# A change to a kernel

A Trainium2 kernel in Tile. Each change is traced through the code before it is run; then its result is given, and at the end why.

## The inputs

From the reference program:

~~~python
D_MODEL = 1024
BATCH = 1
SEQ = 512
DEPTH = 2
GRID_W = 64
CTX_LEN = 256
MIX_WIDTH = D_MODEL
NA_HEADS = 6
NA_HEAD_DIM = 64
NA_WIDTH = NA_HEADS * NA_HEAD_DIM
NA_WIN_H = 8
NA_WIN_W = 16
NA_QBLOCK = 16
NA_STRIP = NA_QBLOCK + NA_WIN_W
DIFF_HEADS = 4
DIFF_QK_DIM = 48
DIFF_V_DIM = 2 * DIFF_QK_DIM
DIFF_WIDTH = DIFF_HEADS * DIFF_V_DIM
DIFF_QBLOCK = 128
ROPE_BASE = 10000.0
CONV_WIDTH = MIX_WIDTH - NA_WIDTH - DIFF_WIDTH
CONV_TAPS = 31
COL_SPLITS = (NA_WIDTH, NA_WIDTH, DIFF_WIDTH, DIFF_WIDTH,
              NA_WIDTH, NA_WIDTH, DIFF_WIDTH, DIFF_WIDTH,
              CONV_WIDTH, CONV_WIDTH, CONV_WIDTH)
IN_COLS = 4 * NA_WIDTH + 4 * DIFF_WIDTH + 3 * CONV_WIDTH
EPS = 1e-6
NEG_INF = -1e30
CHUNK = 64
NORM_EPS = 1e-6
FFN_HALF = 0.5
D_FF = 2816
A_HEAD_DIM = 64
A_WIDTH = D_MODEL // 2
A_HEADS = A_WIDTH // A_HEAD_DIM
W_LORA = 64
A_LORA = 64
G_LORA = 128
GN_EPS = 64e-5
A_PROJ = 3 * A_WIDTH + W_LORA + A_LORA + G_LORA
B_WIDTH = D_MODEL // 2
B_BLOCKS = 8
def setup_inputs(seed=0):
    out = dict(first_inputs(seed))
    for name, value in second_inputs(seed + 1).items():
        if name != "x":
            out[name + "_2"] = value
    return out
def setup_inputs(seed=0):
    import zlib
    import numpy as np
    out = dict(_drawn_inputs(seed))
    spreads = {}
    factors = {'na_rpb': 8.0,
     'diff_lq1': 3.847,
     'diff_lk1': 3.18,
     'conv_b': 3.907,
     'conv_ln_b': 6.978,
     'l0_k_k_2': 34.151,
     'l0_k_a_2': 4.872,
     'l0_lnx_b_2': 5.23,
     'l0_gate_a_b_2': 8.0,
     'l0_gate_x_b_2': 8.0,
     'l0_ffn2_post_g_2': 3.397,
     'l1_ffn1_post_g_2': 3.596,
     'l1_ffn2_pre_g_2': 3.256,
     'l1_ffn2_post_g_2': 4.622,
     'l1_mix_post_g_2': 3.031}
    for name, (base, spread) in spreads.items():
        noise = np.random.default_rng([zlib.crc32(name.encode()), seed]).standard_normal(out[name].shape)
        drawn = base * np.exp(spread * noise) if base else spread * noise
        out[name] = __import__('jax').numpy.asarray(drawn.astype(out[name].dtype))
    for name, factor in factors.items():
        out[name] = (out[name] * factor).astype(out[name].dtype)
    return out
~~~

## The kernel

This version passes the check below. Parts that the changes do not touch are left out, as marked.

~~~python
import math
from collections import deque
from contextlib import ExitStack
from itertools import chain, islice
import numpy as np
import concourse.bass as bass
import concourse.tile as tile
from concourse import mybir
F32 = mybir.dt.float32
F32R = mybir.dt.float32r
BF16 = mybir.dt.bfloat16
I32 = mybir.dt.int32
# ... lines 13 to 15 left out
PSUM = bass.MemoryType.PSUM
D = 1024
T = 512
TC = 256
FF = 2816
NT = 4
KC = 8
NEG = -1e30
NBLK = ((0, 2), (0, 3), (1, 4), (2, 4))
NB0 = (0, 2, 5, 8)
def pack_feat(w):
    K, N = w.shape
    return w.reshape(K // 128, 128, N // 128, 128).transpose(2, 1, 0, 3).reshape(N // 128, 128, K)
def pack_tok(w, kcs):
    K, N = w.shape
# ... lines 31 to 66 left out
def na_bias(rpb):
# ... lines 68 to 71 left out
    for b, (lo, hi) in enumerate(NBLK):
        for kb in range(lo, hi):
            qc = b * 16 + np.arange(16)
            kc = kb * 16 + np.arange(16)
            st = np.clip(qc - 8, 0, 48)
            ok = (kc[None, :] >= st[:, None]) & (kc[None, :] < st[:, None] + 16)
            dc = np.clip(kc[None, :] - qc[:, None] + 15, 0, 30)
# ... lines 79 to 96 left out
        self.parts, self.at, self.n = [], {}, 0
    def add(self, name, a):
        self.at[name] = (self.n, self.n + a.shape[1])
# ... lines 100 to 109 left out
def layout(inp):
    i = {k: np.asarray(v) for k, v in inp.items()}
    f32 = np.float32
    A = {'x': perm_tokens(i['x'][0]), 'ctx': i['ctx'][0]}
# ... lines 114 to 135 left out
    before = (p[None, :] < p[:, None]).astype(f32)
# ... lines 137 to 179 left out
    A = {n: np.ascontiguousarray(a) for n, a in A.items()}
# ... lines 181 to 206 left out
class Kern:
# ... lines 208 to 215 left out
        self.two, self.acc_es = None, ExitStack()
# ... lines 217 to 222 left out
        self.ident = self.k('ident')
# ... lines 224 to 227 left out
        self.plan, self.ready, self.flip = deque(), deque(), 0
# ... lines 229 to 236 left out
    def mm(self):
        return self.mmp.tile([128, 512], F32, name="mm", tag="mm")
    def gm(self):
        return self.mmp.tile([128, 512], F32, name="gm", tag="gm")
    def bank(self):
        self.flip ^= 1
        return self.mm() if self.flip else self.gm()
# ... lines 244 to 275 left out
    def wform(self, name, i, part, extra):
        nc, H = self.nc, 512
# ... lines 278 to 317 left out
    def rsqrt(self, ss, scale, eps, w=1, floor=None, pool=None):
# ... lines 319 to 342 left out
    def row(self, name, q=None):
# ... lines 344 to 351 left out
    def pre_g(self, x, t, g, nat=False):
# ... lines 353 to 361 left out
        for hf, p in enumerate(ps):
            k0 = hf * 4
            if nat:
                pv = p.rearrange("p (k r c) -> p k r c", k=4, r=8)
                ho = hh[:, k0:k0 + 4, :].rearrange("p k (r b c) -> p k r b c", r=8, b=4)[:, :, :, t, :]
                lo = hl[:, k0:k0 + 4, :].rearrange("p k (r b c) -> p k r b c", r=8, b=4)[:, :, :, t, :]
            else:
                pv = p.rearrange("p (k c) -> p k c", k=4)
# ... lines 370 to 385 left out
        nc.scalar.activation(xn, x, AF.Copy, scale=r)
# ... lines 387 to 397 left out
    def first_start(self, tiles, m):
        nc = self.nc
        fl = Filler()
        with self.tc.tile_pool(name="fs", bufs=1) as fs, self.tc.tile_pool(name="fw", bufs=8) as self.raws:
# ... lines 402 to 430 left out
            def apply(half):
                for k in range(half * 4, half * 4 + 4):
                    for i, hh, hl, cs in ((0, self.hh, self.hl, slice(0, T)), (1, self.ch, self.cl, slice(T, T + TC))):
                        h, A, B = hT[:, k, cs], m[:, i, 8 + k:9 + k], m[:, i, k:k + 1]
# ... lines 435 to 459 left out
    def gemm_tok_g(self, src, base, nk, streams, done, late0=2):
        nc = self.nc
        ch = out_chunks(nk)
# ... lines 463 to 504 left out
    def post_done(self, xs, g, half, next_pre, part, store=None):
        nc = self.nc
        st, last, old = {}, [iter(())], [iter(())]
# ... lines 508 to 570 left out
        pr = fp.tile([128, 3, 256], F32, name="pr", tag="pr", bufs=2)[:, 0:2].rearrange("p a n -> p (a n)")
# ... lines 572 to 579 left out
    def hidden_fast(self, get, fp, tp, t, ah, al):
# ... lines 581 to 584 left out
        z = fp.tile([128, 3, 256], F32, name="pr", tag="pr", bufs=2)
        p1 = tp.tile([128, 1, 256], F32, name="p1", tag="p1", bufs=2)
# ... lines 587 to 607 left out
        pr = z[:, 1:3].rearrange("p a n -> p (a n)")
# ... lines 609 to 657 left out
    def mods(self, l, m, groups):
        nc = self.nc
        cv = self.cvec.rearrange("p k s t -> p k (s t)")
        for n in groups:
            g = MOD[n]
            p = self.gm()
            for c in range(4):
                w = self.get(f'w_mod{l}', n * 4 + c)
                for wi in range(2 if w[1] is not None else 1):
                    for k in range(2):
                        cc = cv if w[1] is not None else self.cfull
# ... lines 669 to 687 left out
    def gate_row(self, m, i, l, tag):
# ... lines 689 to 691 left out
        for hf in range(2):
            p = self.mm()
            for k in range(4):
                c = 16 + hf * 4 + k
                nc.tensor.matmul(p[:, k * 128:(k + 1) * 128], m[:, i, c:c + 1].to_broadcast([128, 128]), self.ident, start=True, stop=True)
            nc.vector.tensor_tensor(g[:, hf * 512:(hf + 1) * 512], r[:, hf * 512:(hf + 1) * 512], p, ALU.mult)
        return g
    def first_proj_tok(self, name, upd, evac, mod=None):
# ... lines 700 to 703 left out
        for c in range(4):
            w = self.get(name, c)
            for t, p in enumerate(ps):
                hx = (self.hh, self.hl) if t < 4 else (self.ch, self.cl)
# ... lines 708 to 714 left out
            if mod:
                l, m, n = mod
                w = self.get(f'w_mod{l}', n * 4 + c)
                q = self.mm()
# ... lines 719 to 721 left out
                nc.scalar.copy(self.mrow4[c * 32:c * 32 + 4], q[0:4])
                if c == 3:
                    self.mod_columns(l, m, MOD[n], self.mrow4, self.mm())
            yield
    def first_proj_feat(self, name, i, upd, evac):
# ... lines 727 to 729 left out
        evac(p, slice(0, T))
        yield 24 * 216
        if upd:
            p = self.gm()[:, :TC]
            self.gemm_feat(p, w, self.ch, self.cl)
            evac(p, slice(T, T + TC))
# ... lines 736 to 751 left out
    def first_layer(self, l, qk, xcs, m, mnext):
# ... lines 753 to 758 left out
        with self.tc.tile_pool(name=f"ap{l}", bufs=1) as ap:
# ... lines 760 to 795 left out
            for i in range(2):
                wa, wb = self.get(f'cv_a{l}', i), self.get(f'cv_b{l}', i)
                for n, z, y in zs:
                    hx = (self.hh, self.hl) if n == T else (self.ch, self.cl)
                    pa, pb = self.gm()[:, :n], self.mm()[:, :n]
# ... lines 801 to 803 left out
                    nc.scalar.activation(th, pb, AF.Tanh, scale=0.5)
                    zo = z[:, i, 15:15 + n]
                    if n == T:
                        for b in range(4):
                            bs = slice(b * 128, (b + 1) * 128)
# ... lines 809 to 812 left out
            def conv():
                cw = self.v(f'conv_w{l}')
                for n, z, y in zs:
                    for i in range(2):
# ... lines 817 to 824 left out
                        nc.scalar.activation(o, o, AF.Identity, bias=self.v(f'conv_b{l}', i), scale=0.5)
                    nt = n // 128
                    st = ap.tile([128, 4, 6], F32, name="bst", tag="bst")
                    mv = ap.tile([128, 4, 2], F32, name="bmv", tag="bmv")
                    yn = z.rearrange("p i n -> p (i n)")[:, 0:2 * n].rearrange("p (t f) -> p t f", f=256)
                    pss = [self.mm() for _ in range(nt // 2)]
                    for t in range(nt):
                        p = pss[t // 2][:, (t % 2) * 256:(t % 2) * 256 + 256]
                        for i in range(2):
                            nc.tensor.transpose(p[:, i * 128:(i + 1) * 128], y[:, i, t * 128:(t + 1) * 128], self.ident)
                    for t in range(nt):
                        p = pss[t // 2][:, (t % 2) * 256:(t % 2) * 256 + 256]
                        nc.vector.bn_stats(st[:, t], p)
                        nc.vector.bn_aggr(mv[:, t], st[:, t])
# ... lines 839 to 843 left out
                    for i in range(2):
                        p = self.mm()
                        for t in range(nt):
                            nc.tensor.transpose(p[:, t * 128:(t + 1) * 128], yn[:, t, i * 128:(i + 1) * 128], self.ident)
                        sw = y[:, i]
                        nc.scalar.activation(sw, p[:, :n], AF.Silu, bias=self.v(f'conv_ln_b{l}', i), scale=self.v(f'conv_ln_g{l}', i))
# ... lines 850 to 856 left out
            def silu(g):
                def evac(p, cs):
                    nc.scalar.activation(g[:, cs], p, AF.Tanh, scale=0.5)
# ... lines 860 to 862 left out
            def roped(dst):
                def evac(t, p):
                    o = dst(t).rearrange("p (g n) -> p g n", g=8)[:, :, 0:48]
                    p8 = p.rearrange("p (g n) -> p g n", g=8)
                    if t >= 4:
                        nc.scalar.copy(o, p8)
                        return
                    t2 = eroom()[:, :384].rearrange("p (g n) -> p g n", g=8)
                    C = rope[:, t * 96:t * 96 + 48].unsqueeze(1).to_broadcast([128, 8, 48])
                    nc.vector.tensor_tensor(o, p8, C, ALU.mult)
                    for h in range(2):
                        for b in range(2):
                            c, d = h * 24 + b * 12, h * 24 + 12 - b * 12
                            S = rope[:, t * 96 + 48 + c:t * 96 + 60 + c].unsqueeze(1).to_broadcast([128, 8, 12])
                            nc.vector.tensor_tensor(t2[:, :, c:c + 12], p8[:, :, d:d + 12], S, ALU.mult)
# ... lines 878 to 882 left out
            def kparts(k, p, cs):
                for h in range(2):
                    r, o = slice(h * 64, h * 64 + 64), slice(64 - h * 64, 128 - h * 64)
                    nc.scalar.copy(k[r, h, cs], p[r])
                    nc.vector.tensor_tensor(k[o, h, cs], p[r], k[r, h, cs].bitcast(F32), ALU.subtract)
            def qparts(q, ql, p, cs, scale):
                part = int(cs.start >= T)
                q, ql, cs = q[part], ql[part], slice(cs.start - part * T, cs.stop - part * T)
                for h in range(2):
                    r, o = slice(h * 64, h * 64 + 64), slice(64 - h * 64, 128 - h * 64)
                    nc.scalar.activation(q[r, h, cs], p[r], AF.Copy, scale=scale)
                    nc.scalar.activation(q[o, h, cs], p[r], AF.Copy, scale=scale)
                    nc.vector.scalar_tensor_tensor(ql[r, h, cs], p[r], scale, q[r, h, cs].bitcast(F32), ALU.mult, ALU.subtract)
# ... lines 896 to 903 left out
            def scores(dst, op, h, t, cs):
                k, q, ql = op
                qs = slice(t % 4 * 128, t % 4 * 128 + 128)
                nc.tensor.matmul(dst, q[t // 4][:, h, qs], k[:, h, cs], start=True, stop=False)
                nc.tensor.matmul(dst, ql[t // 4][:, h, qs], k[:, h, cs], start=False, stop=True)
            class Diff:
                scale = 48 ** -0.5
# ... lines 911 to 914 left out
                def prep(s, h):
                    op = Diff.ops[h] = operands()
                    for src, ts, parts in ((lambda t: ktok[:, t], ((0, 4), (4, 6)), lambda p, cs: kparts(op[0], p, cs)),
                                           (lambda t: qtok[t], ((4, 6), (0, 4))[0 if upd else 1:], lambda p, cs: qparts(op[1], op[2], p, cs, 1.0))):
                        for t0, t1 in ts:
                            p = self.mm()
                            for t in range(t0, t1):
                                nc.tensor.transpose(p[:, (t - t0) * 128:(t - t0 + 1) * 128], src(t)[:, h * 128:(h + 1) * 128], self.ident)
                            parts(p[:, :(t1 - t0) * 128], slice(t0 * 128, t1 * 128))
                            yield
                def S(s):
                    s.s = []
                    for m in range(2):
                        z = self.acc().rearrange("p a n -> p (a n)")
                        for c0, c1 in ((0, 512), (512, 768)) if s.t < 4 else ((512, 768),):
                            scores(z[:, c0:c1], Diff.ops[s.h], m, s.t, slice(c0, c1))
                        s.s.append(z)
                def soft(s):
# ... lines 933 to 935 left out
                    for m in range(2):
                        nc.vector.tensor_reduce(mx[:, m:m + 1], s.s[m][:, k0:768], AX.X, ALU.max)
                        nc.vector.tensor_scalar(mx[:, m:m + 1], mx[:, m:m + 1], -s.scale, None, ALU.mult)
                    for m in range(2):
                        nc.scalar.activation(s.e[m][:, k0:768], s.s[m][:, k0:768], AF.Exp, bias=mx[:, m:m + 1], scale=s.scale, accum_out=sm[:, m:m + 1])
# ... lines 941 to 947 left out
                def tr(s):
                    s.w = troom(768).rearrange("p (b n) -> p b n", b=6)
                    for b0, b1 in ((0, 4), (4, 6)) if s.t < 4 else ((4, 6),):
                        p = self.mm()
                        for b in range(b0, b1):
                            nc.tensor.transpose(p[:, (b - b0) * 128:(b - b0 + 1) * 128], s.e[:, b * 128:(b + 1) * 128], self.ident)
                        nc.scalar.copy(s.w[:, b0:b1].rearrange("p b n -> p (b n)"), p[:, :(b1 - b0) * 128])
                def C(s):
                    p = self.mm()
# ... lines 957 to 960 left out
                    nc.scalar.activation(o, p[:, :96], AF.Copy, scale=s.r)
                    j = eroom()
                    nc.scalar.activation(j[:, :96], o, AF.Square, accum_out=dss[:, s.t * 4 + s.h:s.t * 4 + s.h + 1])
            class Local:
# ... lines 965 to 969 left out
                def S(s):
# ... lines 971 to 975 left out
                    for h in range(2):
                        z = self.acc().rearrange("p a n -> p (a n)")
                        if s.nl:
                            scores(z[:, 512 - s.nl:512], Local.ops[s.pr], h, s.t, slice(s.lo * 128, s.hi * 128))
                        scores(z[:, 512:768], Local.ops[s.pr], h, s.t, slice(512, 768))
                        s.s.append(z)
                def soft(s):
# ... lines 983 to 985 left out
                    for h in range(2):
                        z = s.s[h][:, 768 - n:768]
                        if s.nl:
                            nc.vector.tensor_tensor_reduce(out=s.e[h][:, :n], in0=z, in1=s.bias[:, h, 640 - n:640], op0=ALU.add, op1=ALU.max,
                                                           scale=1.0, scalar=NEG, accum_out=mx[:, h:h + 1])
# ... lines 991 to 1002 left out
                def tr(s):
                    s.w = troom(1280).rearrange("p (b h n) -> p b h n", b=5, h=2)
                    nb = s.hi - s.lo + 2
                    for b0 in range(0, nb, 2):
                        b1 = min(b0 + 2, nb)
                        p = self.mm()
                        for b in range(b0, b1):
                            for h in range(2):
                                c = ((b - b0) * 2 + h) * 128
                                nc.tensor.transpose(p[:, c:c + 128], s.e[h][:, b * 128:(b + 1) * 128], self.ident)
                        (nc.scalar.copy if b0 < 4 else nc.vector.tensor_copy)(s.w[:, b0:b1].rearrange("p b h n -> p (b h n)"), p[:, :(b1 - b0) * 256])
                def C(s):
                    p = self.mm()
# ... lines 1016 to 1019 left out
                    for h in range(2):
                        r = slice(h * 64, h * 64 + 64)
# ... lines 1022 to 1038 left out
            def diff_norm():
                r = self.rsqrt(dss, 1.0 / 96, 1e-6, nq * 4)
                for t in range(nq):
# ... lines 1042 to 1044 left out
                    p = self.mm()
                    for i in range(3):
                        nc.tensor.transpose(p[:, i * 128:(i + 1) * 128], qtok[t][:, i * 128:(i + 1) * 128], self.ident)
# ... lines 1048 to 1050 left out
            def collect(g, k, scale):
                for hh, hl, cs in [(self.hh, self.hl, slice(0, T))] + ([(self.ch, self.cl, slice(T, W))] if upd else []):
                    if scale == 1.0:
                        self.split(hh[:, k], hl[:, k], g[:, cs])
                    else:
                        nc.scalar.activation(hh[:, k], g[:, cs], AF.Copy, scale=scale)
                        nc.vector.scalar_tensor_tensor(hl[:, k], g[:, cs], scale, hh[:, k].bitcast(F32), ALU.mult, ALU.subtract)
# ... lines 1058 to 1070 left out
            for n, (nm, up, ev) in enumerate((('df_k', True, roped(lambda t: ktok[:, t])), ('df_q', upd, roped(lambda t: qtok[t])),
                               ('df_v', True, lambda t, p: nc.scalar.copy(vdf[:, t], p)),
                               ('na_v', True, lambda t, p: nc.scalar.copy(vna[:, t], p)))):
                for _ in self.first_proj_tok(f'{nm}{l}', up, ev, (1, mnext, n) if upd else (1, m, n + 2) if n > 1 else None):
# ... lines 1075 to 1086 left out
            def up(f, *args):
                with self.tc.high_priority(offset=0):
                    f(*args)
            for n, u in enumerate(units):
# ... lines 1091 to 1109 left out
                up(u.S)
                up(u.soft)
                if n:
                    up(units[n - 1].norm)
                if isinstance(u, Diff) and u.h < 3:
                    if n % nq == nq - pace['prep']:
                        pre = Diff.prep(None, u.h + 1)
                    up(next, pre, None)
                fl.run(pace['part'])
                if n >= LT:
                    up(units[n - LT].tr)
                fl.run(1 - pace['part'])
                if n >= LT:
                    up(units[n - LT].C)
# ... lines 1124 to 1137 left out
    def stick(self, sp, oh, ol, out):
        nc, a = self.nc, self.a
        zero = sp.tile([128, 1], F32, name="zero")
        nc.vector.memset(zero, 0.0)
        one, nought = nc.gpsimd.to_reg(1.0), nc.gpsimd.to_reg(0.0)
# ... lines 1143 to 1150 left out
        def qkv(pr):
            p = yield from proj('sv', pr)
            vf = sp.tile([128, T], F32, name="vf", tag="vf")
            nc.scalar.copy(vf, p)
            p = yield from proj('sk', pr)
            k = [sp.tile([128, T], F32R, name="k" + z, tag="k" + z, bufs=2) for z in 'hl']
            self.split(k[0], k[1], p)
            p = self.gm()
            for t in range(NT):
                nc.tensor.transpose(p[:, t * 128:(t + 1) * 128], vf[:, t * 128:(t + 1) * 128], self.ident)
            v = [sp.tile([128, T], F32R, name="v" + z, tag="v" + z, bufs=3) for z in 'hl']
# ... lines 1162 to 1164 left out
            q = [sp.tile([128, T], F32R, name="q" + z, tag="q" + z, bufs=2) for z in 'hl']
            self.split(q[0], q[1], p)
            ops[pr] = q, k, v
        class Unit:
            def __init__(s, pr, i):
                s.pr, s.i, s.n = pr, i, 128 * (i + 1)
            def S(s):
                q, k, _ = ops[s.pr]
                n, qs = s.n, slice(s.i * 128, (s.i + 1) * 128)
                z = self.acc()
                for x, y in ((0, 0), (0, 1), (1, 0)):
                    for h in range(2):
                        r = slice(h * 64, h * 64 + 64)
                        nc.tensor.matmul(z[:, h, :n], q[x][r, qs], k[y][r, :n], start=(x + y == 0), stop=(x == 1))
                b = s.b = sp.tile([128, 2, T], F32, name="b", tag="b", bufs=3)
                o = s.o = sp.tile([128, 2, T], F32, name="o", tag="o", bufs=2)
                nc.scalar.activation(o[:, :, :n], z[:, :, :n], AF.Sigmoid, scale=-0.125)
                nc.scalar.activation(b[:, :, :n], z[:, :, :n], AF.Sigmoid, scale=0.125)
                d = slice(n - 128, n)
# ... lines 1184 to 1186 left out
            def soft(s):
                b, o, n = s.b, s.o, s.n
                for h in range(2):
                    ro = o[:, h, :n][:, ::-1]
                    nc.vector.tensor_tensor_scan(ro, ro, zero.to_broadcast([128, n]), 1.0, ALU.mult, ALU.add)
                nc.vector.tensor_tensor(b[:, :, :n - 1], b[:, :, :n - 1], o[:, :, 1:n], ALU.mult)
            def tr(s, w):
                for k0 in range(0, s.i + 1, 2):
                    k1 = min(k0 + 2, s.i + 1)
                    p = self.mm()
                    for kb in range(k0, k1):
                        for h in range(2):
                            c = ((kb - k0) * 2 + h) * 128
                            nc.tensor.transpose(p[:, c:c + 128], s.b[:, h, kb * 128:(kb + 1) * 128], self.ident)
                    pv = p.rearrange("p (k h n) -> p k h n", k=2, h=2)[:, :k1 - k0]
                    self.split(w[0][:, k0:k1, :, s.i % 2], w[1][:, k0:k1, :, s.i % 2], pv)
        prm = lambda u: u.rearrange("p (b r c) -> p r b c", r=8, b=4)
        def C(pr, j, w):
# ... lines 1205 to 1207 left out
            for h in range(2):
                todo = [(kb, x, y) for kb in range(last + 1) for x, y in ((0, 0), (0, 1), (1, 0))]
                todo.append(todo.pop(2))
                for n, (kb, x, y) in enumerate(todo):
                    cs = slice(128 if kb == last else 0, 256)
                    m = w[y][:, kb, h].rearrange("p i n -> p (i n)")[:, cs]
                    nc.tensor.matmul(p[:, h, cs], v[x][:, kb * 128:(kb + 1) * 128], m, start=(n == 0), stop=(n == len(todo) - 1))
            for h in range(2):
                hs = slice(h * 64, h * 64 + 64)
                nat = p[hs, h].rearrange("p (r b c) -> p r b c", r=4, b=4)
                self.split(prm(oh[hs, pr])[:, 4 * j:4 * j + 4], prm(ol[hs, pr])[:, 4 * j:4 * j + 4], nat)
# ... lines 1219 to 1226 left out
        for n in range(len(units) + LAG):
            if n in (28, 32):
                fl.set(islice(out, 6), 6 * 1300, 4)
            if n < len(units):
                units[n].S()
# ... lines 1232 to 1234 left out
            if 0 <= n - 2 < len(units):
                u = units[n - 2]
                if u.i % 2:
                    w = [sp.tile([128, u.i + 1, 2, 2, 128], F32R, name=f"w{u.i}{z}", tag=f"w{u.i}{z}") for z in 'hl']
# ... lines 1239 to 1245 left out
    def even(self, sp, oh, ol, room, out):
# ... lines 1247 to 1257 left out
        ch = lambda u: u.rearrange("p (c n) -> p c n", c=8)
        H = [slice(0, 64), slice(64, 128)]
        omu = sp.tile([128, 14], F32, name="omu")
        nc.vector.tensor_scalar(omu, self.v('mu'), -1.0, 1.0, ALU.mult, ALU.add)
        hv = sp.tile([128, 5, 4], F32, name="hv")
        for j, n in enumerate(('w0', 'a0', 'k_a', 'gate_a_b', 'gate_x_b')):
            nc.vector.tensor_scalar(hv[:, j], self.v(n), 0.5, None, ALU.mult)
        lm = sp.tile([128, 4, 4], F32, name="lm")
# ... lines 1266 to 1271 left out
        sp2 = sp.tile([128, 2, 4], F32, name="sp2")
        nc.vector.tensor_scalar(sp2[:, 0], lm[:, 3], 2.0, None, ALU.mult)
        nc.vector.tensor_scalar(sp2[:, 1], lm[:, 3], -4.0, None, ALU.mult)
        def big(name, bufs=1):
            return sp.tile([128, T], F32, name=name, tag=name, bufs=bufs)
        def tmp(name):
            return sp.tile([128, T], F32, name="w", tag="w", bufs=5)
        def tmp2(name):
            return sp.tile([128, T], F32, name="u", tag="u", bufs=2)
# ... lines 1281 to 1286 left out
            return p
        def shifted(j, name):
            p = yield from proj(j)
            s_ = sp.tile([128, T + 1], F32, name="shl", tag="shl")
            nc.gpsimd.memset(s_[:, 0:1], 0.0)
            nc.scalar.activation(s_[:, 1:], p, AF.Copy, scale=self.v('mu', j))
            o = room[:, 2048 + ne:2560 + ne] if name == "glo" else big(name, 2 if name == 'v' else 1)
            nc.vector.scalar_tensor_tensor(o, p, omu[:, j:j + 1], s_[:, :T], ALU.mult, ALU.add)
            return o
        lora = yield_all(shifted(12, "lora"))
        nc.scalar.activation(lora[0:64], lora[0:64], AF.Tanh)
        glo = yield_all(shifted(13, "glo"))
        nc.scalar.activation(glo, glo, AF.Tanh, scale=0.5)
        nc.vector.tensor_scalar(glo, glo, 0.5, 0.5, ALU.mult, ALU.add)
        cdec = math.exp(-0.5)
        st = {}
        bvs = [big("bv0"), big("bv1"), room[:, 2560 + ne:3072 + ne]]
        def rkv(pr, n):
            st.setdefault(pr, {})[n] = yield from shifted('rkv'.index(n) * 4 + pr, n)
        def prep(pr, bank):
            s = st[pr]
            r, k, v = s['r'], s['k'], s['v']
            ps = slice(pr * 128, (pr + 1) * 128)
            pw = bank()
            nc.tensor.matmul(pw, wa2[0:64, ps], lora[0:64], start=True, stop=True)
            cs = tmp("cs")
            nc.scalar.activation(cs, pw, AF.Tanh, bias=hv[:, 0, pr:pr + 1], scale=0.5)
            pa = bank()
            nc.tensor.matmul(pa, wa2[64:128, ps], lora[64:128], start=True, stop=True)
            ta = tmp("ta")
            nc.scalar.activation(ta, pa, AF.Tanh, bias=hv[:, 1, pr:pr + 1], scale=0.5)
            sq = tmp("sq")
            nc.scalar.activation(sq, k, AF.Square, scale=self.v('k_k', pr))
            yield 1700
            nc.vector.tensor_scalar(cs, cs, 0.5, 0.5, ALU.mult, ALU.add)
            for g in (slice(0, 256), slice(256, 512)):
                nc.vector.tensor_tensor_scan(cs[:, g], E('run'), cs[:, g], 0.0, ALU.mult, ALU.add)
            Dx = sp.tile([128, 8, 65], F32, name="Dx", tag="Dx")
            nc.gpsimd.memset(Dx[:, :, 0:1], 1.0)
            nc.scalar.activation(Dx[:, :, 1:], ch(cs), AF.Exp, scale=-cdec)
            dc = s['dc'] = sp.tile([128, 8], F32, name="dc", tag="dc", bufs=2)
            nc.gpsimd.tensor_copy(dc, Dx[:, :, 64])
            Di = tmp("Di")
            nc.scalar.activation(Di, cs, AF.Exp, scale=cdec)
            pn = bank()
            for t in range(NT):
                nc.tensor.matmul(pn[:, t * 2:t * 2 + 2], sq[:, t * 128:(t + 1) * 128], E('head'), start=True, stop=True)
            nr = self.rsqrt(pn[:, 0:8], None, None, 8, floor=1e-24, pool=False)
            yield 1700
            pt = bank()
            for t in range(NT):
                nc.tensor.transpose(pt[0:2, t * 128:(t + 1) * 128], nr[:, t * 2:t * 2 + 2], self.ident)
            nT = tmp("nT")[0:2]
            nc.vector.tensor_copy(nT, pt[0:2])
            yield 900
            pk = bank()
            nc.tensor.matmul(pk, E('heads')[0:2, :], nT, start=True, stop=True)
# ... lines 1344 to 1354 stand in the diff
            nc.vector.scalar_tensor_tensor(be, be, 0.5, Di, ALU.mult, ALU.mult)
            kh = ta
            nc.vector.tensor_scalar(kh, ta, -1.0, hv[:, 2, pr:pr + 1], ALU.add, ALU.mult)
            nc.vector.scalar_tensor_tensor(kh, kh, 1.0, k, ALU.add, ALU.mult)
            yield 2000
            kt = sq
            nc.vector.tensor_tensor(kt, kh, Di, ALU.mult)
            nc.vector.scalar_tensor_tensor(kh, r, self.v('r_k', pr), kh, ALU.mult, ALU.mult)
            MTa = s['MTa'] = sp.tile([128, 8, 64], F32, name="MTa", tag="MTa")
# ... lines 1364 to 1378 stand in the diff
                d = tmp("d")[:, 0:256].rearrange("p (c n) -> p c n", c=4)
                nc.gpsimd.tensor_tensor(d, MTa[:, cs], E('diag').unsqueeze(1).to_broadcast([128, 4, 64]), ALU.mult)
# ... lines 1381 to 1391 stand in the diff
            bv = s['bv'] = bvs[pr % 3]
            nc.vector.tensor_tensor(bv, pb, v, ALU.mult)
            yield 900
            s.update(be=be, kt=kt)
# ... lines 1396 to 1415 stand in the diff
            MTa, Z = s['MTa'], s['Z']
            half = lambda n, b=1: [sp.tile([128, 4, 64], F32, name=f"{n}{g}", tag=f"{n}{g}", bufs=b) for g in range(2)]
            X, Y = half("X"), half("Y", 2)
            s['Y'] = Y
            bc = lambda u: u.unsqueeze(1).to_broadcast([128, 4, 64])
            eq = E('eq16')
            R = []
            for g in range(2):
                R.append(self.acc())
                for c in range(2):
                    x = tmp("R")
                    nc.vector.tensor_tensor(x.rearrange("p (n i) -> p n i", i=16), Z[:, g * 4 + c * 2:g * 4 + c * 2 + 2].rearrange("p c t -> p (c t)").unsqueeze(2).to_broadcast([128, 32, 16]),
                                            eq.unsqueeze(1).to_broadcast([128, 32, 16]), ALU.mult)
# ... lines 1429 to 1431 left out
            for i in range(1, 15):
                for g in range(2):
                    z = Z[:, g * 4:g * 4 + 4]
                    n = 15 - i
                    x = sp.tile([128, 4, 14], F32, name="zx", tag="zx", bufs=2)[:, :, :n]
                    nc.vector.tensor_tensor(x, R[g][:, :, i + 1:, i], z[:, :, i:i + 1].to_broadcast([128, 4, n]), ALU.mult)
# ... lines 1438 to 1440 left out
            nc.vector.tensor_tensor(Z, Z, eq.unsqueeze(1).to_broadcast([128, 8, 16]), ALU.add)
            dg = E('diag').rearrange("p (b t) -> p b t", b=4)
            for g in range(2):
                for b in range(4):
                    nc.gpsimd.tensor_tensor(Y[g][:, :, b * 16:b * 16 + 16], Z[:, g * 4:g * 4 + 4], dg[:, b].unsqueeze(1).to_broadcast([128, 4, 16]), ALU.mult)
                nc.vector.transpose(X[g].rearrange("p c n -> p (c n)"), Y[g].rearrange("p c n -> p (c n)"))
            yield
            ch4 = lambda u: u.rearrange("p (c n) -> p c n", c=4)
            def times(out, lt, rhs):
                for c in range(4):
                    for h in H:
                        nc.tensor.matmul(out[h, c], lt(h, c), rhs(h, c), start=True, stop=True)
            for b in (16, 32):
                for g in range(2):
                    q = self.acc()
                    p = ch4(q[:, 1, 0:256])
                    times(p, lambda h, c: MTa[h, g * 4 + c], lambda h, c: X[g][h, c])
                    Tm = sp.tile([128, 4, 64], F32, name="Tm", tag="Tm", bufs=2)
                    nc.vector.tensor_tensor(Tm, p, bc(E(f'lev{b}')), ALU.mult)
                    p = ch4(q[:, 0, 0:256])
                    times(p, lambda h, c: Tm[h, c], lambda h, c: Y[g][h, c])
                    nc.vector.tensor_tensor(Y[g], Y[g], p, ALU.add)
                    if b == 16:
                        nc.vector.transpose(X[g].rearrange("p c n -> p (c n)"), Y[g].rearrange("p c n -> p (c n)"))
# ... lines 1465 to 1506 stand in the diff
                nc.vector.bn_stats(bs[:, c], ya[:, c])
            for c in range(8):
                nc.vector.bn_aggr(mv[:, c], bs[:, c])
            yield 1700
            rs = self.rsqrt(mv[:, :, 1], 1.0, 64e-5, 8, pool=True)
            nc.vector.tensor_tensor(ya, ya, mv[:, :, 0:1].to_broadcast([128, 8, 64]), ALU.subtract)
            nc.vector.tensor_tensor(ya, ya, rs.unsqueeze(2).to_broadcast([128, 8, 64]), ALU.mult)
            yield 1700
        def finish(pr):
            s = st[pr]
            ya, bv = s['y'], s['bv']
# ... lines 1518 to 1526 stand in the diff
            yield 1800
            pg = self.gm()
            nc.tensor.matmul(pg, g2[:, ps], glo, start=True, stop=True)
            nc.vector.tensor_tensor(yf, yf, pg, ALU.mult)
            self.split(prm(oh[:, row]), prm(ol[:, row]), nat(yf))
            yield 1100
        ru = {}
        def lru_x(j):
            p = yield from proj(14 + j)
            xb = sp.tile([128, T + 3], F32, name="xb", tag="xb")
            nc.gpsimd.memset(xb[:, 0:3], 0.0)
            nc.scalar.copy(xb[:, 3:], p)
# ... lines 1539 to 1544 left out
        def lru(j):
            js = slice(j * 128, (j + 1) * 128)
# ... lines 1547 to 1554 left out
            nc.scalar.activation(t2, pa, AF.Tanh, bias=hv[:, 3, j:j + 1], scale=0.5)
            a = sp.tile([128, T], F32, name="la", tag="la")
            nc.scalar.activation(a, t2, AF.Exp, bias=sp2[:, 1, j:j + 1], scale=sp2[:, 1, j:j + 1])
            nc.scalar.activation(t2, t2, AF.Tanh, bias=sp2[:, 0, j:j + 1], scale=sp2[:, 0, j:j + 1])
# ... lines 1559 to 1561 left out
            nc.scalar.activation(ti, px, AF.Tanh, bias=hv[:, 4, j:j + 1], scale=0.5)
            yield 1700
            nc.vector.scalar_tensor_tensor(ti, ti, 1.0, xc, ALU.add, ALU.mult)
            nc.scalar.activation(t2, t2, AF.Sqrt, scale=0.25)
# ... lines 1566 to 1575 left out
        def high(g, by=100):
            while True:
                with self.tc.high_priority(offset=by):
                    if next(g, g) is g:
                        return
                yield
        def steps(*gens):
            gens = list(gens)
            while gens:
                for g in list(gens):
                    if next(g, gens) is gens:
# ... lines 1587 to 1602 left out
        for _ in chain(high(prep(0, self.mm)), steps(high(inverse(0)), tokens(0, self.mm))):
# ... lines 1604 to 1617 left out
def body(nc, tc, a, vat, kat, stages=None):
    names = ['A0', 'A1', 'F01', 'M0', 'F02', 'F11', 'M1', 'F12']
    first, last = (0, 7) if stages is None else (names.index(stages[0]), names.index(stages[1]))
    run = lambda n: first <= names.index(n) <= last
    with ExitStack() as es:
        K = Kern(nc, tc, a, vat, kat, es)
# ... lines 1624 to 1631 left out
        else:
            with ExitStack() as fs:
                fx = K.fx = fs.enter_context(tc.tile_pool(name="fx", bufs=1))
                K.rope = fx.tile([128, 384], F32, name="rope")
                nc.gpsimd.dma_start(K.rope, a['rope'])
                K.ch = fx.tile([128, KC, TC], F32R, name="ch")
# ... lines 1638 to 1650 left out
                for l in range(2):
# ... lines 1652 to 1660 left out
                    with ExitStack() as bs:
# ... lines 1662 to 1666 left out
                        streams = [(K.hh, K.hl, t, t) for t in range(NT)] + ([(K.ch, K.cl, t, 4 + t) for t in range(2)] if upd else [])
                        tiles = xs() + ([xc[:, t, :] for t in range(2)] if upd else [])
                        def next_pre(xx, t):
# ... lines 1670 to 1673 left out
                            return K.pre_mod(xx, t - 4, m2[:, 1, 8:16], m2[:, 1, 0:8], K.ch, K.cl)
# ... lines 1675 to 1699 left out
        def pre(name, nat):
            if name is None:
# ... lines 1702 to 1704 left out
        def ffn(name, nxt, nat):
            nonlocal x
            with ExitStack() as bs:
                K.open_boundary(bs)
                with ExitStack() as f:
                    fp = f.enter_context(tc.tile_pool(name="fp", bufs=1))
                    ts = ExitStack()
                    tp = ts.enter_context(tc.tile_pool(name="tp", bufs=1))
# ... lines 1713 to 1715 left out
                    def back():
                        nonlocal x
                        ts.close()
                        K.xp = f.enter_context(tc.tile_pool(name="xp", bufs=1))
# ... lines 1720 to 1723 left out
        def mixer(name, f, w, nxt, spill):
            nonlocal x
            with ExitStack() as ms:
# ... lines 1727 to 1734 left out
                with tc.tile_pool(name="sp", bufs=1) as sp:
                    if spill:
                        xstore(x)
                        f(sp, oh, ol, xt().rearrange("p t d -> p (t d)"), g)
                    else:
                        f(sp, oh, ol, g)
# ... lines 1741 to 1777 left out
~~~

## The check

Each version is built for the chip and then run in the instruction-level simulator with its race detector on. The run must end, and the outputs must be finite and agree with the reference within bounds. A version can fail by a data race, a semaphore race, a deadlock, NaN or inf, wrong values, a read of memory that it has not written, or a refusal by the build. The simulator fills memory that was never written with NaN and refuses most reads of bytes that still belong to an earlier tile. Tile gives a tile its slot at its first write; tiles of one tag take their slots in the order in which the code first writes them, while other ready work may be reordered; a deadlock over slots is found when the kernel is built.

## Change 1, to the kernel above

~~~diff
--- before.py
+++ after.py
@@ -1344,11 +1344,9 @@
             kk = tmp("kk")
             nc.vector.scalar_tensor_tensor(kk, k, self.v('k_k', pr), pk, ALU.mult, ALU.mult)
             yield 900
-            g = sp.tile([128, 2, 8, 2, 64], F32, name="G", tag="G", bufs=2)
-            G = s['G'] = [g[:, 0], g[:, 1]]
-            for h in range(2):
-                nc.vector.scalar_tensor_tensor(G[h][H[h], :, 0], ch(kk)[H[h]], -1.0, Dx[H[h], :, 0:64], ALU.mult, ALU.mult)
-                nc.gpsimd.tensor_tensor(G[h][H[h], :, 1], ch(r)[H[h]], Dx[H[h], :, 1:], ALU.mult)
+            G = s['G'] = sp.tile([128, 8, 2, 64], F32, name="G", tag="G", bufs=2)
+            nc.vector.scalar_tensor_tensor(G[:, :, 0], ch(kk), -1.0, Dx[:, :, 0:64], ALU.mult, ALU.mult)
+            nc.vector.tensor_tensor(G[:, :, 1], ch(r), Dx[:, :, 1:], ALU.mult)
             yield 1100
             be = cs
             nc.vector.scalar_tensor_tensor(be, ta, 1.0, kk, ALU.add, ALU.mult)
@@ -1364,15 +1362,17 @@
             MTr = s['MTr'] = sp.tile([128, 8, 64], F32, name="MTr", tag="MTr", bufs=2)
             Z = s['Z'] = sp.tile([128, 8, 16], F32, name="Z", tag="Z")
             up = E('upper')
-            def products(z, flip, g):
-                m = bank().rearrange("p (c j n) -> p c j n", c=4, j=2)
-                for c in range(4):
-                    for h in range(2):
-                        cc = g * 4 + c
-                        nc.tensor.matmul(m[H[h ^ flip], c], z[H[h], cc * 64:(cc + 1) * 64], G[h][H[h], cc], start=True, stop=True)
+            KT = s['KT'] = sp.tile([128, 8, 2, 64], F32, name="KT", tag="KT", bufs=2)
+            def products(z, g):
+                m = bank().rearrange("p (q j n) -> p q j n", q=4, j=2)
+                for q in range(4):
+                    h = H[q % 2]
+                    for par in range(2):
+                        c = (g * 2 + q // 2) * 2 + par
+                        nc.tensor.matmul(m[H[par], q], z[h, c * 64:(c + 1) * 64], G[h, c], start=True, stop=True)
                 return m
             for g in range(2):
-                m = products(be, 0, g)
+                m = products(be, g)
                 cs = slice(g * 4, g * 4 + 4)
                 nc.vector.tensor_tensor(MTa[:, cs], m[:, :, 0], up[:, 0:64].unsqueeze(1).to_broadcast([128, 4, 64]), ALU.mult)
                 nc.vector.tensor_tensor(MTr[:, cs], m[:, :, 1], up[:, 64:128].unsqueeze(1).to_broadcast([128, 4, 64]), ALU.mult)
@@ -1381,11 +1381,9 @@
                 nc.vector.tensor_reduce(Z[:, cs], d.rearrange("p c (b t) -> p c t b", b=4), AX.X, ALU.add)
                 yield 1800
             for g in range(2):
-                m = products(kt, 1, g)
-                for h in range(2):
-                    o = 1 - h
-                    nc.vector.tensor_tensor(G[h][H[o], g * 4:g * 4 + 4].rearrange("p c j n -> p c (j n)"), m[H[o]].rearrange("p c j n -> p c (j n)"),
-                                            up[H[o]].unsqueeze(1).to_broadcast([64, 4, 128]), ALU.mult)
+                m = products(kt, g)
+                nc.vector.tensor_tensor(KT[:, g * 4:g * 4 + 4].rearrange("p c j n -> p c (j n)"), m.rearrange("p c j n -> p c (j n)"),
+                                        up.unsqueeze(1).to_broadcast([128, 4, 128]), ALU.mult)
                 yield 1800
             pb = bank()
             nc.tensor.matmul(pb, E('block'), kh, start=True, stop=True)
@@ -1396,20 +1394,15 @@
         def tokens(pr, bank):
             s = st[pr]
             be, kt, v, dc = (s[n] for n in ('be', 'kt', 'v', 'dc'))
-            B = s['B'] = sp.tile([128, 2, 8, 64], F32, name="B", tag="B", bufs=2)
-            VS = s['VS'] = sp.tile([128, 2, 8, 64], F32, name="VS", tag="VS", bufs=2)
-            for z, dst, flip in ((be, B, 0), (kt, B, 1), (v, VS, 1)):
-                if z is not v:
-                    nc.gpsimd.tensor_tensor(ch(z), ch(z), dc.unsqueeze(2).to_broadcast([128, 8, 64]), ALU.mult)
+            for z in (be, kt):
+                nc.gpsimd.tensor_tensor(ch(z), ch(z), dc.unsqueeze(2).to_broadcast([128, 8, 64]), ALU.mult)
             yield 10
-            for z, dst, flip in ((v, VS, 1), (be, B, 0), (kt, B, 1)):
+            for z, n in ((v, 'V'), (be, 'Bb'), (kt, 'Bk')):
                 p = bank()
                 for t in range(4):
                     nc.tensor.transpose(p[:, t * 128:(t + 1) * 128], z[:, t * 128:(t + 1) * 128], self.ident)
-                pv = p.rearrange("p (t h n) -> p t h n", t=4, h=2)
-                for par in range(2):
-                    for h in range(2):
-                        (nc.scalar.copy if par else nc.vector.tensor_copy)(dst[H[h ^ flip], h, par::2], pv[H[par], :, h])
+                d = s[n] = sp.tile([128, 4, 128], F32, name=n, tag=n, bufs=2)
+                nc.scalar.copy(d.rearrange("p t n -> p (t n)"), p)
                 yield 1500
         def inverse(pr):
             s = st[pr]
@@ -1465,42 +1458,47 @@
                     yield
         def recur(pr):
             s = st[pr]
-            G, VS, Y, MTr, B, dc = (s[n] for n in ('G', 'VS', 'Y', 'MTr', 'B', 'dc'))
-            ya = s['y'] = sp.tile([128, 8, 64], F32, name="ya", tag="ya", bufs=2)
-            SD = None
+            G, KT, V, Y, MTr, Bb, Bk, dc = (s[n] for n in ('G', 'KT', 'V', 'Y', 'MTr', 'Bb', 'Bk', 'dc'))
+            ya = s['y'] = sp.tile([128, 4, 128], F32, name="ya", tag="ya", bufs=2)
+            S = SD = None
+            hs = [slice(0, 64), slice(64, 128)]
+            j2 = lambda u: u.rearrange("p j n -> p (j n)")
             for c in range(8):
-                pc, py = self.mm(), self.mm()
-                for j, p in ((0, pc), (1, py)):
-                    for h in range(2):
-                        kr = slice(0, 128) if c else H[1 - h]
-                        nc.tensor.matmul(p[H[h], 0:64], G[h][kr, c, j], VS[kr, h, c], start=True, stop=j == 0)
-                Xs = sp.tile([128, 64], F32, name="Xs", tag="Xs", bufs=2)
-                nc.scalar.copy(Xs, pc[:, 0:64])
-                yield
+                t, L = c // 2, H[c % 2]
+                p1, p2 = self.mm(), self.mm()
                 for h in range(2):
-                    nc.tensor.matmul(pc[H[h], 64:128], Y[c // 4][H[h], c % 4], Xs[H[h]], start=True, stop=True)
-                for h in range(2):
-                    nc.scalar.copy(VS[H[h], h, c], pc[H[h], 64:128])
+                    nc.tensor.matmul(p1[:, hs[h]], j2(KT[L, t * 2 + h]), V[L, t, hs[h]], start=True, stop=c == 0)
+                    if c:
+                        nc.tensor.matmul(p1[:, hs[h]], j2(G[H[h], c]), S[H[h]], start=False, stop=True)
+                Xs = sp.tile([128, 128], F32, name="Xs", tag="Xs", bufs=2)
+                nc.scalar.copy(Xs[L], p1[0:64, 0:128])
                 yield
                 if c < 7:
                     for h in range(2):
-                        nc.tensor.matmul(pc[H[h], 128:192], B[:, h, c], VS[:, h, c], start=True, stop=True)
+                        nc.tensor.matmul(p2[H[h], 128:192], Bk[L, t, hs[h]], V[L, t, hs[h]], start=True, stop=False)
                 for h in range(2):
-                    nc.tensor.matmul(py[H[h], 0:64], MTr[H[h], c], VS[H[h], h, c], start=False, stop=True)
+                    nc.tensor.matmul(p2[L, hs[h]], Y[t // 2][L, t % 2 * 2 + h], Xs[L, hs[h]], start=True, stop=True)
+                U = sp.tile([128, 128], F32, name="U", tag="U", bufs=2)
+                nc.scalar.copy(U[L], p2[L, 0:128])
+                yield
                 if c < 7:
                     for h in range(2):
-                        if SD is None:
-                            nc.vector.tensor_copy(VS[H[h], h, c + 1], pc[H[h], 128:192])
-                        else:
-                            nc.vector.tensor_tensor(VS[H[h], h, c + 1], pc[H[h], 128:192], SD[H[h]], ALU.add)
+                        nc.tensor.matmul(p2[H[h], 128:192], Bb[L, t, hs[h]], U[L, hs[h]], start=False, stop=True)
+                for h in range(2):
+                    nc.tensor.matmul(p1[64:128, hs[h]], MTr[L, t * 2 + h], U[L, hs[h]], start=False, stop=True)
+                if c < 7:
+                    S = sp.tile([128, 64], F32, name="S", tag="S", bufs=2)
+                    if SD is None:
+                        nc.vector.tensor_copy(S, p2[:, 128:192])
+                    else:
+                        nc.vector.tensor_tensor(S, p2[:, 128:192], SD, ALU.add)
                 if c < 6:
                     SD = sp.tile([128, 64], F32, name="SD", tag="SD", bufs=2)
-                    for h in range(2):
-                        nc.scalar.activation(SD[H[h]], VS[H[h], h, c + 1], AF.Copy, scale=dc[H[h], c + 1:c + 2])
-                nc.scalar.copy(ya[:, c], py[:, 0:64])
+                    nc.scalar.activation(SD, S, AF.Copy, scale=dc[:, c + 1:c + 2])
+                nc.scalar.copy(ya[L, t], p1[64:128, 0:128])
                 yield
         def norm(pr):
-            ya = st[pr]['y']
+            ya = st[pr]['y'].rearrange("p t (h n) -> p (t h) n", h=2)
             bs = sp.tile([128, 8, 6], F32, name="gst", tag="gst")
             mv = sp.tile([128, 8, 2], F32, name="gmv", tag="gmv")
             for c in range(8):
@@ -1518,9 +1516,8 @@
             ps = slice(pr * 128, (pr + 1) * 128)
             row = 3 + pr if pr < 3 else 7
             pf = self.gm()
-            for c in range(8):
-                for h in H:
-                    nc.tensor.matmul(pf[h, c * 64:(c + 1) * 64], ya[h, c], self.ident[h, h], start=True, stop=True)
+            for t in range(4):
+                nc.tensor.transpose(pf[:, t * 128:(t + 1) * 128], ya[:, t], self.ident)
             yf = tmp2("yf")
             nc.scalar.activation(yf, pf, AF.Identity, bias=self.v('lnx_b', pr), scale=self.v('lnx_g', pr))
             nc.gpsimd.tensor_tensor(yf, yf, bv, ALU.add)
~~~

### Trace

1. The hunks in order.
- H1: `G` shrinks to [128,8,2,64] (tag G, bufs 2) and is written on all 128 partitions by two VectorE instructions.
- H2: new tile `KT` [128,8,2,64], bufs 2. `products` writes `m[H[par], q]` from operands on `H[q % 2]`, in one bank from `bank()`.
- H3: the `kt` products go into `KT` on 128 partitions.
- H4: `B` and `VS` are replaced by `V`, `Bb`, `Bk` [128,4,128], bufs 2, each one ScalarE copy of a transposed bank.
- H5: `recur` is rewritten with banks `p1`, `p2` (tag mm) and tiles `Xs`, `U`, `S`, `SD`. `ya` becomes [128,4,128] and `norm` views it as `(t h) n`.
- H6: `finish` uses four 128×128 transposes into `pf`.

2. H1. `ch(kk)`, `ch(r)` and `Dx[:, :, 0:64]` are [128,8,64] and all start at partition 0. Both halves `G[:, :, 0]` and `G[:, :, 1]` are written before `products` reads them. The operands are SBUF inputs on VectorE, which is legal.

3. H2, indices. With `c = (g * 2 + q // 2) * 2 + par`, g=0 gives:
- q=0: h=H[0], c=0,1.
- q=1: h=H[1], c=0,1.
- q=2: h=H[0], c=2,3.
- q=3: h=H[1], c=2,3.

For g=1, q=3 the values are c=6,7, the last chunks. Slot `g*4+q` equals `t*2+head` with t = c//2, and the partition half is the chunk parity. `recur` reads `KT[L, t * 2 + h]`, `MTr[L, t * 2 + h]` and `Y[t // 2][L, t % 2 * 2 + h]` with `L = H[c % 2]`, and these indices agree. All 4×128 columns of `m` are written on both halves before they are read.

4. H2, row tiles. The Trainium skill, "TensorE: Matmul & The Clock Gate", states that the row position of a matmul is the start partition of its operands, the column position is the start partition of its output, and matmuls on distinct row groups run concurrently. The Trainium skill, "PSUM — Partial Sum Buffer", states that two TensorE writes from different row tiles of one tiling mode into one bank and quadrant collide. Tile gives two TensorE instructions queue order only, which does not cover this case.

The old line `m[H[h ^ flip], c]` tied each row tile to one output half. For flip 0, row 0 wrote partitions 0-63 and row 64 wrote partitions 64-127, so the two row tiles never shared a quadrant. The new line, for g=0, issues:
- q=0, par=0: row 0, partitions 0-63, columns 0:128.
- q=0, par=1: row 0, partitions 64-127, columns 0:128.
- q=1, par=0: row 64, partitions 0-63, columns 128:256.
- q=1, par=1: row 64, partitions 64-127, columns 128:256.
- q=2, par=0: row 0 again, partitions 0-63, columns 256:384.

`m` is one [128,512] fp32 tile, 2 KiB per partition, which is one bank. The first and third matmuls are 64×64 tiles from rows 0 and 64, and both write quadrants 0 and 1 of that bank. Does anything separate them? Only one matmul stands between them. Their operands `be` and `G` are complete before the first matmul, and no reader of `m` comes until all eight are issued. No wait orders the pair, so this is a PSUM bank conflict. It occurs in `prep(0, self.mm)`, at the first call of `products`.

5. H3. `up` is used on all 128 partitions as [128,4,128], with one PSUM input and one SBUF input. `KT[:, 0:4]` and `KT[:, 4:8]` are both written before `recur` reads them. This hunk holds the second pair of `products` calls, each with the conflict of step 4.

6. H4. Transpose t puts tokens t·128 to t·128+127 on the partitions, so chunk 2t sits in H[0] and chunk 2t+1 in H[1], and the columns hold (head, n). The reads `V[L, t, hs[h]]`, `Bb[L, t, hs[h]]` and `Bk[L, t, hs[h]]` match this layout. Each tile is fully written by its copy, and the `dc` scaling of `be` and `kt` is unchanged.

7. H5, bank `p1`, c=0.
- h=0 writes `p1[:, 0:64]` with start=True, clearing the written-bits on all four quadrants and setting columns 0:64.
- h=1 writes `p1[:, 64:128]` with start=True, clearing the whole bank's bits again and setting columns 64:128 only.
- Later, `p1[64:128, hs[0]]` is written by `MTr[L, t * 2 + h]` with start=False.

Are the bits of columns 0:64 still set for that last write? They are not, because the second start cleared them. The product overwrites the r-part of head 0 instead of adding to it, while head 1 accumulates correctly. The old code kept the heads on different partition halves of `py`. From c=0 on, `ya[L, t]` loses a term for head 0.

8. H5, bank `p1`, c≥1. At c=1, L=H[1]:
- h=0: `KT[L, ...]` is row 64, and it is followed at once by `G[H[0], c]` at row 0. Both write `p1[:, 0:64]`, the same bytes, from different row tiles.
- h=1: both matmuls are row 64, but the first follows the row-0 write into the same bank.

At c=2 (L=H[0]) the mismatch falls on h=1, and at c=7 it falls on h=0. This is a further row-tile conflict on every trip after the first.

9. H5, bank `p2`, c=0.
- The `Bk` matmuls write `p2[H[h], 128:192]` with start=True, on disjoint quadrants per head.
- Next, `p2[L, hs[h]]` with start=True clears the bank's bits on the quadrants of L, partitions 0-63.
- `Bb` with start=False then finds clear bits on H[0] and overwrites the `Bk·V` term there. H[1] still accumulates.

At c=1 the loss moves to head 1. At c=7 both groups are skipped by `if c < 7`. The state `S` is wrong from c=0, with finite values.

10. H5, reads and slots. `Xs[L]` and `U[L]` are written on half L and read only on L. `S` is written at trip c<7 and read at c+1. `SD` is written for c<6 and read at c+1≤6. Each tag needs at most two live tiles, and bufs is 2. `ya[L, t]` covers both halves for t=0..3 over c=0..7. The pool size of tag mm is in lines left out, but the old code also held two mm tiles per trip.

11. H5 `norm` and H6. The view [128,8,64] gives statistics per token and head over 64 channels. Transposing `ya[:, t]` yields features on partitions and tokens t·128 onward in columns, the order `yf` expects. The lines after the loop read all 512 columns, and all are written.

12. Space per partition, counting bufs. The removed bytes are G 8 KiB, B 8 KiB and VS 8 KiB, 24 KiB in all. The added bytes are KT 8 KiB, V/Bb/Bk 12 KiB, Xs 512 B, U 1 KiB and S 512 B, 22 KiB in all. The pool shrinks by 2 KiB.

13. Weighing. The build should accept the kernel, since shapes, engines, slots and space hold. The row-tile conflict of step 4 is unordered on every schedule and comes in `prep(0)`, before any `recur`. Step 8 repeats it on identical bytes. The cleared written-bits of steps 7 and 9 come later in the run and show only in the final comparison, as finite wrong values. The race detector should stop the run first at `products`. If it let the row-tile pairs through, the version would still fail on values.

Verdict before the run: it fails with a data race (chance of passing: 2 in 100).

### Result

The version failed with a data race.

~~~text
PsumBankConflict: PSUM bank conflict (core 0): PE WRITE(mm_13249) and the earlier PE WRITE(mm_13249) both use PSUM bank 2, partitions 0-31, and nothing orders them: the earlier instruction is PE instruction #7410 and engine PE is only synchronized with PE instructions through #7392. PSUM collision: two Tensor Engine matmuls from different row tiles (stationary operands at SBUF partitions 0 and 64, tiling mode 64x64) write the same PSUM bank quadrant (partitions 0-63 and 0-63) without ordering. The PE array runs different row tiles of one tiling mode concurrently; on trn2 this is NRT error 1004 (PSUM_COLLISION) at 4 or more fp32 columns per matmul and silently wrong sums at 1-2 columns.
Prior Instruction I-13250 :  PE Matmult wait:S[DVE_49]>=1758 out=[dt.float32@mm_13249_set:[[512, 64], [1, 128]]] in=[dt.float32@G_13220_set:[[1024, 64], [1, 128]], dt.float32@w_13122_set:[[512, 64], [1, 64]]] start_tensor_calc=True stop_tensor_calc=True tile_size=(64, 64) tile_position=(0, 0) 
Current Instruction I-13252 :  PE Matmult out=[dt.float32@mm_13249_set+128:[[512, 64], [1, 128]]] in=[dt.float32@G_13220_set+65536:[[1024, 64], [1, 128]], dt.float32@w_13122_set+32768:[[512, 64], [1, 64]]] start_tensor_calc=True stop_tensor_calc=True tile_size=(64, 64) tile_position=(64, 0) 
~~~

## Trying a fix

Step 4: I-13250 and I-13252 are `products` q=0 and q=1, par=0, from rows 0 and 64 into `mm_13249`. Each quadrant of this bank needs one row tile, or a wait or an explicit drain between two. Steps 7, 8 and 9 find the same slip, and cleared bits, in `p1` and `p2`.

~~~diff
--- before.py
+++ after.py
@@ -1367,12 +1367,12 @@
                 m = bank().rearrange("p (q j n) -> p q j n", q=4, j=2)
                 for q in range(4):
-                    h = H[q % 2]
+                    h = H[g]
                     for par in range(2):
-                        c = (g * 2 + q // 2) * 2 + par
+                        c = q * 2 + par
                         nc.tensor.matmul(m[H[par], q], z[h, c * 64:(c + 1) * 64], G[h, c], start=True, stop=True)
                 return m
             for g in range(2):
                 m = products(be, g)
-                cs = slice(g * 4, g * 4 + 4)
+                cs = slice(g, 8, 2)
                 nc.vector.tensor_tensor(MTa[:, cs], m[:, :, 0], up[:, 0:64].unsqueeze(1).to_broadcast([128, 4, 64]), ALU.mult)
                 nc.vector.tensor_tensor(MTr[:, cs], m[:, :, 1], up[:, 64:128].unsqueeze(1).to_broadcast([128, 4, 64]), ALU.mult)
@@ -1383,5 +1383,5 @@
             for g in range(2):
                 m = products(kt, g)
-                nc.vector.tensor_tensor(KT[:, g * 4:g * 4 + 4].rearrange("p c j n -> p c (j n)"), m.rearrange("p c j n -> p c (j n)"),
+                nc.vector.tensor_tensor(KT[:, g::2].rearrange("p c j n -> p c (j n)"), m.rearrange("p c j n -> p c (j n)"),
                                         up.unsqueeze(1).to_broadcast([128, 4, 128]), ALU.mult)
                 yield 1800
@@ -1467,16 +1467,17 @@
                 t, L = c // 2, H[c % 2]
                 p1, p2 = self.mm(), self.mm()
-                for h in range(2):
-                    nc.tensor.matmul(p1[:, hs[h]], j2(KT[L, t * 2 + h]), V[L, t, hs[h]], start=True, stop=c == 0)
+                for h in (1 - c % 2, c % 2):
+                    nc.tensor.matmul(p1[:, hs[h]], j2(KT[L, t * 2 + h]), V[L, t, hs[h]], start=h != c % 2, stop=c == 0)
+                Xs = sp.tile([128, 128], F32, name="Xs", tag="Xs", bufs=2)
+                for h in (c % 2, 1 - c % 2):
                     if c:
                         nc.tensor.matmul(p1[:, hs[h]], j2(G[H[h], c]), S[H[h]], start=False, stop=True)
-                Xs = sp.tile([128, 128], F32, name="Xs", tag="Xs", bufs=2)
-                nc.scalar.copy(Xs[L], p1[0:64, 0:128])
+                    nc.scalar.copy(Xs[L, hs[h]], p1[0:64, hs[h]])
                 yield
+                for h in range(2):
+                    nc.tensor.matmul(p2[L, hs[h]], Y[t // 2][L, t % 2 * 2 + h], Xs[L, hs[h]], start=True, stop=True)
                 if c < 7:
                     for h in range(2):
                         nc.tensor.matmul(p2[H[h], 128:192], Bk[L, t, hs[h]], V[L, t, hs[h]], start=True, stop=False)
-                for h in range(2):
-                    nc.tensor.matmul(p2[L, hs[h]], Y[t // 2][L, t % 2 * 2 + h], Xs[L, hs[h]], start=True, stop=True)
                 U = sp.tile([128, 128], F32, name="U", tag="U", bufs=2)
                 nc.scalar.copy(U[L], p2[L, 0:128])
~~~

Each `products` bank now holds one head, hence one row tile, and slots `g`, `g + 2` and so on keep the layout. In `p1` the first `Xs` copy separates the rows, and only the first matmul starts. In `p2` the starts precede `Bk`, whose bits survive until `Bb`. No tile or bank is added. The risks are the same-bank wait before the second `G` matmul, and a non-start first write onto clear bits; both follow known rules, so a pass is likely. Chance of passing: 82 in 100.

The patched version stopped with an error in the simulator.

~~~text
RuntimeError: I-13665: start=False matmul into mm_13662 outside an open accumulation group in that PSUM bank (none started, already stopped, or the data belongs to another group): missing start=True?
~~~

### A second try, on top of the first

The bank conflict of `products` is gone; the patch fell short in `recur`. I-13665 is a start=False matmul into `mm_13662`. That fits the second `KT` matmul at c=0: the first one starts and, by `stop=c == 0`, already stops its group, and the second names other columns. The simulator wants a non-start matmul here to continue an open group, so one start for two heads is no way out. The same slip waits in `MTr`, which adds to `p1` after its heads have stopped. Giving each head its own start would clear the other's bits, as step 7 found. The repair has to open, fill and close each group before the next, with one row tile between waits. The other head's `G` product and `MTr` therefore become closed groups in `p2`, added by VectorE, and each `Bk` runs directly before its `Bb`.

~~~diff
--- before.py
+++ after.py
@@ -1467,17 +1467,23 @@
                 t, L = c // 2, H[c % 2]
                 p1, p2 = self.mm(), self.mm()
-                for h in (1 - c % 2, c % 2):
-                    nc.tensor.matmul(p1[:, hs[h]], j2(KT[L, t * 2 + h]), V[L, t, hs[h]], start=h != c % 2, stop=c == 0)
+                for h in range(2):
+                    own = c > 0 and h == c % 2
+                    nc.tensor.matmul(p1[:, hs[h]], j2(KT[L, t * 2 + h]), V[L, t, hs[h]], start=True, stop=not own)
+                    if own:
+                        nc.tensor.matmul(p1[:, hs[h]], j2(G[L, c]), S[L], start=False, stop=True)
                 Xs = sp.tile([128, 128], F32, name="Xs", tag="Xs", bufs=2)
-                for h in (c % 2, 1 - c % 2):
-                    if c:
-                        nc.tensor.matmul(p1[:, hs[h]], j2(G[H[h], c]), S[H[h]], start=False, stop=True)
-                    nc.scalar.copy(Xs[L, hs[h]], p1[0:64, hs[h]])
+                if c:
+                    O = H[1 - c % 2]
+                    for j in range(2):
+                        nc.tensor.matmul(p2[L, 256 + j * 64:320 + j * 64], G[O, c, j], S[O], start=True, stop=True)
+                nc.scalar.copy(Xs[L], p1[0:64, 0:128])
+                nc.scalar.copy(ya[L, t], p1[64:128, 0:128])
+                if c:
+                    oc = hs[1 - c % 2]
+                    nc.vector.tensor_tensor(Xs[L, oc], p2[L, 256:320], Xs[L, oc], ALU.add)
+                    nc.vector.tensor_tensor(ya[L, t, oc], p2[L, 320:384], ya[L, t, oc], ALU.add)
                 yield
                 for h in range(2):
                     nc.tensor.matmul(p2[L, hs[h]], Y[t // 2][L, t % 2 * 2 + h], Xs[L, hs[h]], start=True, stop=True)
-                if c < 7:
-                    for h in range(2):
-                        nc.tensor.matmul(p2[H[h], 128:192], Bk[L, t, hs[h]], V[L, t, hs[h]], start=True, stop=False)
                 U = sp.tile([128, 128], F32, name="U", tag="U", bufs=2)
                 nc.scalar.copy(U[L], p2[L, 0:128])
@@ -1485,7 +1491,8 @@
                 if c < 7:
                     for h in range(2):
+                        nc.tensor.matmul(p2[H[h], 128:192], Bk[L, t, hs[h]], V[L, t, hs[h]], start=True, stop=False)
                         nc.tensor.matmul(p2[H[h], 128:192], Bb[L, t, hs[h]], U[L, hs[h]], start=False, stop=True)
                 for h in range(2):
-                    nc.tensor.matmul(p1[64:128, hs[h]], MTr[L, t * 2 + h], U[L, hs[h]], start=False, stop=True)
+                    nc.tensor.matmul(p2[L, 384 + h * 64:448 + h * 64], MTr[L, t * 2 + h], U[L, hs[h]], start=True, stop=True)
                 if c < 7:
                     S = sp.tile([128, 64], F32, name="S", tag="S", bufs=2)
@@ -1497,5 +1504,5 @@
                     SD = sp.tile([128, 64], F32, name="SD", tag="SD", bufs=2)
                     nc.scalar.activation(SD, S, AF.Copy, scale=dc[:, c + 1:c + 2])
-                nc.scalar.copy(ya[L, t], p1[64:128, 0:128])
+                nc.vector.tensor_tensor(ya[L, t], p2[L, 384:512], ya[L, t], ALU.add)
                 yield
         def norm(pr):
~~~

Every group is closed before the next matmul of its bank starts, so no non-start matmul meets a closed or foreign group. `p1` sees only row L. In `p2` the row-O products are read by VectorE before `Y` writes there, which orders the rows. The columns 0:128, 128:192, 256:384 and 384:512 are disjoint, and no bank or tile is added. What remains is the wait that Tile must derive on a shared bank, and slots in left-out lines; a pass is likely. Chance of passing: 86 in 100.

The patched version passed the check.

The run confirms the forecast for the whole patch in the simulator, not on a chip; no hunk was tested alone. It cures the fault. It gives up summing `MTr` and the other head's `G` product in `p1`, and `Bk` ahead of the `U` copy. "one start for two heads is no way out" is too wide. "The repair has to open, fill and close each group before the next" is too strict as well: groups in different banks or quadrants may be open together.

## Why change 1 failed

The rule comes from the Trainium skill, "PSUM — Partial Sum Buffer", and the first message agrees: different row tiles of one tiling mode that write one bank and quadrant with no wait or explicit drain between them collide, whatever the columns. At 128 columns per matmul a chip would raise error 1004 too. The earlier kernel was protected by `m[H[h ^ flip], c]`, which tied each row tile to one output half.

The second fault has a rule of its own. A start clears the written-bits of its whole bank in the quadrants it writes, so the next non-start matmul onto another head's partial sum there replaces that sum instead of adding to it. On a chip a non-start matmul overwrites where the bit is clear and adds where it is set. The simulator is stricter with this kernel's matmuls: it refuses a non-start matmul outside an open accumulation group. The matmul it refused in the first try would have met bits that the start before it had cleared, and on a chip would have overwritten there as intended. A start that comes after the other group is complete does no harm, because only bits are cleared and the data stays.

The trace in hindsight. Step 4 decided it: the pair it called "the first and third matmuls" is the pair in the first message. Step 12 recounts to 24 KiB removed and 22 KiB added.

The first result settles that the build accepts the failing version and that the detector stops at `products`. Placing the conflict in `prep(0, self.mm)`, before any `recur` (steps 4 and 13), rested partly on left-out scheduling lines. Step 10's slot count for tag mm rested on left-out lines and the old code; the patched version also holds two such tiles per trip, and passed.

Steps 7 to 9 follow from the written-bit and row-tile rules, but the original `recur` was not run past `products`. Step 13 expected the cleared bits to show only in the final comparison. The first try's run stopped earlier, on a non-start matmul outside an open group, and `MTr` in the original `p1` also follows stopped groups. A refusal in the original `recur` is therefore the likelier outcome in the simulator. The patched version rewrites all three places.

To carry over. When a change re-indexes matmuls of fewer than 128 rows that share one PSUM bank, list the operand start partition and the output partitions of each matmul. Two different row positions of one tiling mode that write the same quadrant of that bank need separate PSUM tiles, a wait or an explicit drain, even when their columns are disjoint. List the start and stop flags as well: a group that is still to be added to must not share a bank and quadrant with a later start.
